# A change to a kernel

A Trainium2 kernel in raw Bass. Each change is traced through the code before it is run; then its result is given, and at the end why.

## The inputs

From the reference program:

~~~python
D_MODEL = 1024
BATCH = 1
SEQ = 256
DEPTH = 2
A_HEADS = 4
A_DK = 64
A_DV = 64
B_HEADS = 8
B_GROUPS = 2
B_HPG = B_HEADS // B_GROUPS
B_DH = 64
C_HEADS = 4
C_DH = 64
MIX_WIDTH = A_HEADS * A_DV + B_HEADS * B_DH + C_HEADS * C_DH
D_FF = 4 * D_MODEL
ROPE_THETA = 500000.0
ROT_DIM = B_DH // 4
EPS = 1e-6
NEG_BIG = -1e30
POS_BIG = 1e30
TINY = 1e-30
HGRN_CHUNK = 64
CMP_BLOCK = 32
CMP_STRIDE = 16
CMP_HIDDEN = 128
SEL_BLOCK = 64
SEL_TOPK = 16
WINDOW = 512
NSA_QBLOCK = 64
FOX_QBLOCK = 128
IN_SPLIT = (
    A_HEADS * A_DK, A_HEADS * A_DK, A_HEADS * A_DV, A_HEADS * A_DV,
    B_HEADS * B_DH,
    B_GROUPS * B_DH, B_GROUPS * B_DH,
    B_GROUPS * B_DH, B_GROUPS * B_DH,
    B_GROUPS * B_DH, B_GROUPS * B_DH,
    3 * B_HEADS,
    C_HEADS * C_DH, C_HEADS * C_DH, C_HEADS * C_DH, C_HEADS,
)
IN_WIDTH = sum(IN_SPLIT)
CTX_LEN = 256
GRID_W = 64
HALF = 0.5
D_FF_2 = 2816
N_ADA = 9
CONV_CH = 384
CONV_K = 31
N_HEADS = 8
Q_LORA = 384
KV_LORA = 256
QK_NOPE = 64
def setup_inputs(seed=0):
    out = dict(first_inputs(seed))
    for name, value in second_inputs(seed + 1).items():
        if name != "x":
            out[name + "_2"] = value
    return out
def setup_inputs(seed=0):
    import zlib
    import numpy as np
    out = dict(_drawn_inputs(seed))
    spreads = {}
    factors = {'norm1_g': 2.701,
     'hgrn_lb_logits': 4.128,
     'hgrn_onorm_g': 7.458,
     'nsa_qn_g': 8.0,
     'nsa_kn_g': 8.0,
     'nsa_cmp_pos': 8.0,
     'fox_qn_g': 8.0,
     'fox_kn_g': 8.0,
     'fox_fb': 54.104,
     'ctx_2': 8.0,
     'c_ctx_2': 3.484,
     'b_ada_2': 5.036,
     'g_ffn1_2': 8.0,
     'g_mix_2': 8.0,
     'b_dw_2': 63.257,
     'ln_g_conv_2': 64.0,
     'ln_b_conv_2': 64.0,
     'b_pw_conv_2': 50.68,
     'g_qnorm_2': 8.0,
     'w_uq_2': 4.855,
     'g_kvnorm_2': 8.0,
     'b_fourier_2': 57.067,
     'b_bgate_2': 41.358,
     'g_ffn2_2': 8.0,
     'g_final_2': 7.745}
    for name, (base, spread) in spreads.items():
        noise = np.random.default_rng([zlib.crc32(name.encode()), seed]).standard_normal(out[name].shape)
        drawn = base * np.exp(spread * noise) if base else spread * noise
        out[name] = jnp.asarray(drawn.astype(out[name].dtype))
    for name, factor in factors.items():
        out[name] = (out[name] * factor).astype(out[name].dtype)
    return out
~~~

## The kernel

This version passes the check below. Parts that the changes do not touch are left out, as marked.

~~~python
from contextlib import ExitStack
import itertools
import numpy as np
import concourse.bass as bass
from concourse import mybir
F32 = mybir.dt.float32
U32 = mybir.dt.uint32
F32R = mybir.dt.float32r
BF16 = mybir.dt.bfloat16
ALU = mybir.AluOpType
ACT = mybir.ActivationFunctionType
AX_X = mybir.AxisListType.X
P = 128
D = 1024
KT = D // P
T = 256
TT = T // P
DEPTH = 2
# ... lines 19 to 21 left out
DH = 64
# ... lines 23 to 25 left out
N_CMP = 15
# ... lines 27 to 29 left out
FF1 = 4 * D // P
FF2 = 22
# ... lines 32 to 37 left out
ROPE = 32
# ... lines 39 to 41 left out
COL_GROUP = 32
COL_GROUPS = 4
class Product:
    def __init__(self, chunk, group, n, tiles, split, split0, own, early, shift):
        self.early, self.shift = early, shift
        self.chunk, self.group, self.n, self.tiles, self.cpg = chunk, group, n, tiles, len(tiles)
        self.split, self.split0, self.own = split, split0, own
        self.both_early = (tiles[:2] == (8, 8) and split == (0, 1)) or (tiles == (8,) and split == (0,) and n > 10)
class Segment:
    def __init__(self, pattern, chunk, times, at):
        self.pattern, self.chunk, self.times, self.at = pattern, chunk, times, at
class Group:
    def __init__(self, m, at, i, per):
        self.m, self.at, self.i, self.per = m, at, i, per
# ... lines 56 to 59 left out
SLOTS = 4
SLOT_TILES = 8
# ... lines 62 to 73 left out
ADA_FROM = [0] + list(itertools.accumulate(ADA_QUADS))
# ... lines 75 to 78 left out
ALL_ROWS = 72 * DEPTH
ROWS_AT, ROW_STAGES = {}, (("ffn1", 0, FF2), ("ffn1_out", 0, KT), ("mrg_conv", 0, KT), ("mrg_four", 0, KT),
                           ("ffn2", 0, FF2), ("ffn2_out", 0, KT), ("ffn1", 1, FF2),
                           ("ffn1_out", 1, KT))
for name, l, n in ROW_STAGES:
    ROWS_AT[name, l] = sum(ADA_CHUNKS) + sum(x[2] for x in ROW_STAGES[:len(ROWS_AT)])
# ... lines 85 to 90 stand in the diff
def stream_plan():
    plan, chunk, group, split0 = {}, 0, 0, 0
    order = []
    for l in range(DEPTH):
        order += [("in_t", l, 18, (8,), (0,)), ("in_a", l, 7, (8, 8), ()), ("cmp", l, 1, (8,), ()),
                  ("ada", l, ADA_CHUNKS[l], (8,), ()), ("wo", l, 8, (8,), (0,)),
                  ("up", l, FF1, (8,), (0,)), ("down", l, 8, (8,) * 4, (0, 1, 2, 3))]
    for l in range(DEPTH):
        rows = (8,) if l == 0 else ()
        order += [("ffn1", l, FF2, (8, 8, 8), (0, 1)), ("ffn1_out", l, 8, (8, 8, 6, 8), (0, 1, 2)),
                  ("conv_in", l, CT, (8, 8), (0, 1)), ("lat_in", l, 10, (8,), (0,)),
                  ("uq", l, Q_TILES, (3,), ()), ("uk", l, QH // 2, (2,), ()), ("uv", l, 1, (8,), ()),
                  ("mrg_conv", l, 8, (8, 3) + rows, (0,)), ("mrg_four", l, 8, (8, 4) + rows, (0,)),
                  ("mrg_mla", l, 8, (8, 4), (0,)),
                  ("mix_out", l, 8, (8,), (0,)), ("ffn2", l, FF2, (8, 8) + rows, (0, 1)),
                  ("ffn2_out", l, 8, (8, 8, 6) + rows, (0, 1, 2))]
    for name, l, n, tiles, split in order:
        own = {"in_a": 1, "ffn1": 2, "ffn1_out": 3, "ffn2": 2, "ffn2_out": 3, "mrg_conv": 2,
               "mrg_four": 2}.get(name, len(tiles))
        early, shift = AHEAD.get((name, l), AHEAD.get(name, (1, 0)))
        plan[name, l] = Product(chunk, group, n, tiles, split, split0, own, early, shift)
        chunk += n * len(tiles)
# ... lines 113 to 119 left out
def segments():
    out, seen, pos = [], {}, 0
    for lin in PLAN.values():
        pattern = lin.tiles if len(set(lin.tiles)) > 1 else lin.tiles[:1]
        times = lin.n * lin.cpg // len(pattern)
# ... lines 125 to 140 left out
    at, out = 0, {}
# ... lines 142 to 223 left out
        for name, (at, n) in at_of.items():
# ... lines 225 to 229 left out
def pack_params(a):
    rows = {}
# ... lines 232 to 258 left out
        for name, (at, n) in at_of.items():
# ... lines 260 to 263 left out
def tiles(w):
# ... lines 265 to 273 left out
def pack_stream(a):
# ... lines 275 to 298 left out
    rows = np.concatenate([a["w_ada_2"][l].T.reshape(72, P, 8, P) for l in range(DEPTH)], 0)
# ... lines 300 to 356 left out
class Semaphores:
    def __init__(self, sem):
# ... lines 359 to 452 left out
        self.w_hi = sem("w_hi")
        self.w_lo = sem("w_lo")
        self.norm_value = sem("norm_value")
        self.norm_hi = sem("norm_hi")
        self.hid_lo = sem("hid_lo")
        self.split_normed = sem("split_normed")
        self.consts1 = sem("consts1")
        self.mix_hi = sem("mix_hi")
        self.mix_lo = sem("mix_lo")
        self.mrg_lo = sem("mrg_lo")
        self.branch_w = sem("branch_w")
        self.source_hi = sem("source_hi")
# ... lines 465 to 470 stand in the diff
        def sb(name, shape, dt=F32):
            at = free[0]
            free[0] += -(-4 * int(np.prod(shape[1:])) // 32) * 32
            assert free[0] <= nc.sbuf_usable_end, name
            return nc.alloc_sbuf_tensor_at(name, shape, dt, offset=at)
        def sem(name):
            return stack.enter_context(nc.semaphore(name))
        ring_at = free[0]
        ring = [sb(f"ring{n}", [P, SLOT_TILES * P]) for n in range(SLOTS)]
        w_lo = [nc.alloc_sbuf_tensor_at(f"w_lo{n}", [P, SLOT_TILES * P], F32R, offset=ring_at + 4 * SLOT_TILES * P * n)
# ... lines 481 to 494 stand in the diff
        mrg_hi = nc.alloc_sbuf_tensor_at("mrg_hi", [P, KT, 2 * T], F32R, offset=hid_at + 4 * 10 * 2 * T)
        mrg_lo = nc.alloc_sbuf_tensor_at("mrg_lo", [P, KT, 2 * T], F32R, offset=work_at + 4 * 4096)
        means_r = nc.alloc_sbuf_tensor_at("means_r", [P, 2, 2 * T], F32R, offset=work_at + 4 * 3072)
        con0 = sb("con0", [P, CONST_SETS[0][1]])
        con12 = sb("con12", [P, max(CONST_SETS[1][1], CONST_SETS[2][1] + 2 * D)])
        crow = con12[:, CONST_SETS[2][1]:CONST_SETS[2][1] + 2 * D]
        par0 = sb("par0", [P, PARAM_SETS[0][1]])
        par12 = sb("par12", [P, max(PARAM_SETS[1][1], PARAM_SETS[2][1])])
        mods = sb("mods", [P, DEPTH, 2 * 72])
        conds = sb("conds", [P, D])
        small = sb("small", [P, 405])
        sb("masks", [P, P])
        masks_at = free[0] - 4 * P
        mask_parts = nc.alloc_sbuf_tensor_at("mask_parts", [P, 2, P], BF16, offset=masks_at)
        ident_b, causal_b = mask_parts[:, 0, :], mask_parts[:, 1, :]
        sq = work[:, 4096:8192].rearrange("p (m t) -> p m t", t=2 * T)
        bank = [stack.enter_context(nc.psum_tensor(f"bank{b}", [P, 512], F32)) for b in range(8)]
# ... lines 512 to 525 left out
        limit = sum(x.n * x.cpg for x in PLAN.values()) if 2 in blocks else PLAN["ffn1", 0].chunk
# ... lines 527 to 548 left out
        (sm_b, pr_b, pt_b, rstd, lnb, fa_b, _, vtok_b, sg, kc, sga, mix_b, ada_row) = carve(
# ... lines 550 to 572 left out
        tmp2 = sm_b.rearrange("p (u t) -> p u t", u=2)
        tmp3 = pr_b.rearrange("p (u t) -> p u t", u=2)
# ... lines 575 to 591 left out
        used = [sem(f"used{s}") for s in range(SLOTS)]
        drained = [sem(f"drained{p}") for p in range(2)]
        s = Semaphores(sem)
        def turns(eng, lin, tail=0):
# ... lines 596 to 623 left out
        def slot_of(lin, g, c):
            return (lin.chunk + g.at * lin.cpg + c) % SLOTS
        def turn_of(lin, g, c):
            return (lin.chunk + g.at * lin.cpg + c) // SLOTS + g.i * (g.per * lin.cpg // SLOTS)
        def wait_weights(pe, lin, g, c):
            pe.wait_ge(landed[slot_of(lin, g, c)], (turn_of(lin, g, c) + 1) * 16)
        def split_number(lin, g, j):
            return lin.split0 + g.at * len(lin.split) + j + g.i * (g.per * len(lin.split))
        def split_high(act, lin, g, j):
# ... lines 633 to 635 left out
            slot = slot_of(lin, at, c)
            wait_weights(act, lin, at, c)
            w = lin.tiles[c] * P
            act.activation(w_hi[:, slot, 0:w], ring[slot][:, 0:w], ACT.Copy).then_inc(s.w_hi, 1)
        def wait_last(eng, lin):
            chunk = lin.chunk + (lin.n - 1) * lin.cpg + lin.own - 1
            eng.wait_ge(used[chunk % SLOTS], chunk // SLOTS + 1)
        def second_of(lin):
            if len(lin.split) > 1:
                return Group(0, 0, 0, period(lin.cpg)), lin.split[1]
            return Group(1, 1, 0, period(lin.cpg)), lin.split[0]
        def early_splits(split, eng, lin):
            for j in range(1, lin.early):
                split(eng, lin, Group(0, 0, 0, period(lin.cpg)), j)
        def split_low(eng, lin, g, j):
# ... lines 651 to 653 left out
            slot = slot_of(lin, at, c)
            number = split_number(lin, g, j)
            eng.wait_ge(s.w_hi, number + 1)
            w = lin.tiles[c] * P
            eng.tensor_tensor(w_lo[slot][:, 0:w], ring[slot][:, 0:w], w_hi[:, slot, 0:w].bitcast(F32),
                              ALU.subtract).then_inc(s.w_lo, 1)
        def first_split(split, eng, lin):
            split(eng, lin, Group(0, 0, 0, period(lin.cpg)), 0)
        def splits_ahead(split, eng, lin, g, following=None):
            for j in range(1, len(lin.split) + 1):
                split_ahead(split, eng, lin, g, j, following)
        def split_ahead(split, eng, lin, g, j, following=None):
# ... lines 666 to 674 left out
            elif following is not None and (at == 0 or at == 1 and not following.both_early and following.shift):
                split(eng, following, Group(0, 0, 0, period(following.cpg)), at)
        def wait_split(pe, lin, g, c):
            pe.wait_ge(s.w_lo, split_number(lin, g, lin.split.index(c)) + 1)
        def split_product(pe, lin, g, c, dst, wait_part, x_hi, x_lo, start=True, stop=True, order=None, by_row=False):
            wait_split(pe, lin, g, c)
            slot = slot_of(lin, g, c)
            order = order or range(lin.tiles[c])
            def low_pass(k):
                if g.at == 0:
                    wait_part(0, k)
                pe.matmul(dst, w_lo[slot][:, k * P:(k + 1) * P], x_hi(k), start=(start and k == order[0]), stop=False)
            def high_passes(k):
                high = w_hi[:, slot, k * P:(k + 1) * P]
                pe.matmul(dst, high, x_hi(k), start=False, stop=False)
                if g.at == 0:
                    wait_part(1, k)
                return pe.matmul(dst, high, x_lo(k), start=False, stop=(stop and k == order[-1]))
            if by_row and g.at == 0:
                for k in order:
                    low_pass(k)
                    mm = high_passes(k)
            else:
                for k in order:
                    low_pass(k)
# ... lines 700 to 705 stand in the diff
            return lambda k: hn_lo[:, k, 0:w]
        def parity(lin, g):
            return (lin.group + g.at) % 2
        def wait_banks(pe, lin, g):
            before = (lin.group + g.at) // 2 + g.i * (g.per // 2)
            if not (isinstance(before, int) and before == 0):
                pe.wait_ge(drained[parity(lin, g)], before)
        def wait_products(eng, lin, g):
            c = lin.own - 1
            eng.wait_ge(used[slot_of(lin, g, c)], turn_of(lin, g, c) + 1)
        def wait_drained(eng, lin, m):
            n = lin.group + m
            eng.wait_ge(drained[n % 2], n // 2 + 1)
# ... lines 719 to 745 left out
        def ada_pe(pe, l, t):
            for m in ada_started(l, t):
                h = [m < 4 * n for n in ADA_FROM[1:]].index(True)
                q, c = m // 4 - ADA_FROM[h], m % 4
                slot, turn = ada_chunk(m)
# ... lines 751 to 754 left out
                pe.wait_ge(landed[slot], (turn + 1) * 16)
                if m == 0:
                    pe.wait_ge(s.csilu, 1)
                for i in range(2):
                    k = 2 * c + i
                    rows = slice(k % COL_GROUPS * COL_GROUP, (k % COL_GROUPS + 1) * COL_GROUP)
# ... lines 761 to 763 left out
                mm.then_inc(used[slot], 1)
        def ada_act(act, l, t):
            for h in ada_done(l, t - 1):
                slot, turn = ada_chunk(4 * ADA_FROM[h + 1] - 1)
                act.wait_ge(used[slot], turn + 1)
# ... lines 769 to 771 left out
        def ada_dve(dve, l, t):
            for h in ada_done(l, t - 3):
                dve.wait_ge(s.ada_t, h + 1)
                quads, n = slice(ADA_FROM[h], ADA_FROM[h + 1]), 2 * ADA_QUADS[h]
                to = flat_mods.rearrange("p (q j c) -> p j q c", j=4, c=2)[:, :, quads, :]
# ... lines 777 to 782 left out
        def row_dot(dve, lin, g, c, to):
            slot = slot_of(lin, g, c)
# ... lines 785 to 788 left out
            dve.scalar_tensor_tensor(out=ring[slot][:, :], in0=ring[slot][:, :], scalar=1.0, in1=crow[:, D:2 * D],
                                     op0=ALU.mult, op1=ALU.mult, accum_out=to[:, 1:2]).then_inc(used[slot], 1)
# ... lines 791 to 797 left out
        def row_bias(dve, first, last):
            dve.drain()
            to = flat_mods[:, 2 * first:2 * last].rearrange("p (m c) -> p m c", c=2)
# ... lines 801 to 821 left out
        def norm_act(act, n, lin=None, before=None):
# ... lines 823 to 829 left out
            for c in range(w // T):
# ... lines 831 to 834 left out
                act.activation(rstd[:, t], lnb[:, t], ACT.Exp, scale=-0.5).then_inc(s.rstd, 1)
            if n < 2 * DEPTH:
                for k in range(KT):
                    act.wait_ge(s.norm_value, values_before(n) + k + 1)
                    act.activation(hn_hi[:, k, 0:w], sq[:, k, 0:w], ACT.Copy).then_inc(s.norm_hi, 1)
            elif is_split(n):
                l, which = divmod(n - 2 * DEPTH, 3)
                for k in range(KT):
# ... lines 843 to 847 left out
                    last.then_inc(s.norm_hi, 1)
# ... lines 849 to 866 left out
        def norm_low(dve, n, k):
            w = norm_width(n)
            dve.wait_ge(s.norm_hi, KT * n + k + 1)
# ... lines 870 to 875 left out
            last.then_inc(s.split_normed, 1)
# ... lines 877 to 904 left out
        def unit_scores(pe, x):
# ... lines 906 to 908 left out
            if x.kind == "cmp":
                for h in range(QH):
                    rows = slice(h % 2 * DH, h % 2 * DH + DH)
# ... lines 912 to 915 left out
            for hh in range(2):
                rows = slice(hh * DH, hh * DH + DH)
# ... lines 918 to 1083 left out
        def hg_pe(pe, l, k):
            for n in ([0] if k == SLOT_DIAG else []) + hg_step_at(k, 2):
# ... lines 1086 to 1093 left out
                for kt in range(2):
                    for tt in range(1 if far else TT):
                        for hh in range(2):
                            rows = slice(hh * DH, hh * DH + DH)
# ... lines 1098 to 1104 left out
        def hg_out_pe(pe, l):
            pe.wait_ge(s.hg_sc, (l + 1) * HG_STEPS)
            for kt in range(2):
                for hh in range(2):
                    rows, c0 = slice(hh * DH, hh * DH + DH), 128 + (2 * kt + hh) * DH
# ... lines 1110 to 1144 left out
        def hg_grow_dve(dve, l, n):
            dve.drain()
            if n == FAR:
# ... lines 1148 to 1155 left out
                dve.tensor_tensor(e[:, :, 0, :], e[:, :, 0, :], end(1), ALU.add).then_inc(s.hg_g, 1)
# ... lines 1157 to 1230 left out
        MIX_PARTS = (slice(0, 2), slice(2, 6), slice(6, 8))
        def mix_part(k):
            return 1 if k < 2 else 2 if k < 6 else 3
        def mix_high(act, l, part):
            rows = MIX_PARTS[part]
            act.activation(hn_hi[:, rows, 0:T], mixt[:, rows, :], ACT.Copy).then_inc(s.mix_hi, 1)
        def mix_low(dve, l, part):
            rows = MIX_PARTS[part]
            dve.wait_ge(s.mix_hi, 3 * l + part + 1)
            dve.tensor_tensor(hn_lo[:, rows, 0:T], mixt[:, rows, :], hn_hi[:, rows, 0:T].bitcast(F32),
                              ALU.subtract).then_inc(s.mix_lo, 1)
        def input_product(pe, lin, g, c, dst, norm, w):
            def wait_part(part, k):
                if c == 0:
                    pe.wait_ge((s.norm_hi, s.split_normed)[part], KT * norm + k + 1)
            split_product(pe, lin, g, c, dst, wait_part, normed_hi(w), normed_lo(w))
        def first_pair(pe, lin, n, w):
            at = [(Group(0, 0, 0, period(lin.cpg)), 0), second_of(lin)]
# ... lines 1249 to 1255 left out
            slot = [slot_of(lin, *at[c]) for c in range(2)]
            for c in range(2):
                pe.wait_ge(s.w_lo, lin.split0 + c + 1)
            for k in range(KT):
                pe.wait_ge(s.norm_hi, KT * n + k + 1)
                for c in range(2):
                    pe.matmul(dst[c], w_lo[slot[c]][:, k * P:(k + 1) * P], hn_hi[:, k, 0:w],
                              start=(k == 0), stop=False)
                    pe.matmul(dst[c], w_hi[:, slot[c], k * P:(k + 1) * P], hn_hi[:, k, 0:w], start=False, stop=False)
            for c in range(2):
                for k in range(KT):
                    if c == 0:
                        pe.wait_ge(s.split_normed, KT * n + k + 1)
                    mm = pe.matmul(dst[c], w_hi[:, slot[c], k * P:(k + 1) * P], hn_lo[:, k, 0:w],
                                   start=False, stop=(k == KT - 1))
                mm.then_inc(used[slot[c]], 1)
# ... lines 1272 to 1280 left out
        def hid_low(row):
            return hid_lo_a[:, row, :] if row < FF2 - 2 else hid_lo_b[:, row - FF2 + 2, :]
        def hidden_product(pe, lin, g, before, w):
            for c in range(lin.own):
                row = 8 * c
                split_product(pe, lin, g, c, bank[2 * parity(lin, g)][:, 0:w],
                              lambda part, k: pe.wait_ge(s.hid_lo, before + row + k + 1),
                              lambda k: hid_hi[:, row + k, 0:w], lambda k: hid_low(row + k)[:, 0:w],
                              start=(c == 0), stop=(c == lin.own - 1))
        def up_pe(pe, l):
# ... lines 1291 to 1299 stand in the diff
            which, part = divmod(m, 4)
            slot = slot_of(lin, g, c)
            if part == 0:
                pe.wait_ge(s.blocks, 2 * l + which + 1)
                if l:
                    pe.wait_ge(s.ada_out, 2 * l)
            wait_weights(pe, lin, g, c)
            for i in range(8):
                rows = slice(i % COL_GROUPS * COL_GROUP, (i % COL_GROUPS + 1) * COL_GROUP)
                mm = pe.matmul(bank[1 + 2 * which][rows, 0:P], bc_wide[:, which, 8 * part + i, :],
                               ring[slot][:, i * P:(i + 1) * P],
                               start=(part == 0 and i < COL_GROUPS), stop=(part == 3 and i >= COL_GROUPS))
            mm.then_inc(used[slot], 1)
# ... lines 1313 to 1316 left out
        def block1_pe(pe, l):
# ... lines 1318 to 1320 left out
            for m in range(lin.n):
                g = Group(m, m, 0, period(1))
                wait_banks(pe, lin, g)
                split_product(pe, lin, g, 0, bank[2 * parity(lin, g)][:, 0:T],
                              lambda part, k: pe.wait_ge((s.norm_hi, s.split_normed)[part], KT * 2 * l + k + 1),
                              normed_hi(T), normed_lo(T), by_row=True)
# ... lines 1327 to 1332 left out
            for m in range(lin.n):
# ... lines 1334 to 1338 left out
                for tt in range(TT):
                    q = slice(tt * P, (tt + 1) * P)
                    for k in range(KT):
                        mm = pe.matmul(bank[2 * parity(lin, g)][:, q], sq[:, k, q],
                                       ring[slot_of(lin, g, 0)][:, k * P:(k + 1) * P],
                                       start=(k == 0), stop=(k == KT - 1))
                mm.then_inc(used[slot_of(lin, g, 0)], 1)
# ... lines 1346 to 1394 left out
            for m in range(lin.n):
                g = Group(m, m, 0, period(1))
                wait_banks(pe, lin, g)
                split_product(pe, lin, g, 0, bank[2 * parity(lin, g)][:, 0:T],
                              lambda part, k: pe.wait_ge((s.mix_hi, s.mix_lo)[part], 3 * l + mix_part(k)),
                              normed_hi(T), normed_lo(T))
            up_pe(pe, l)
            lin = PLAN["down", l]
# ... lines 1403 to 1412 stand in the diff
            act.activation(cmp_row[:, which, :], bank[1 + 2 * which][:, 0:P], ACT.Copy).then_inc(s.cmp_row, 1)
        def row_gain(n, m):
            return param(f"norm{n % 2 + 1}@{n // 2}")[:, m:m + 1]
        def row_columns(n):
            return slice(n % 2 * T, (n % 2 + 1) * T)
        def row_high(act, n, m):
            act.activation(hn_hi[:, m, row_columns(n)], res[:, m, 0:T], ACT.Identity,
                           scale=row_gain(n, m)).then_inc(s.norm_hi, 1)
        def row_square(act, l, m):
            if m >= 2:
                act.wait_ge(s.squares, squares_before(2 * l + 1) + m - 1)
            act.activation(tmp3[:, m % 2, T:2 * T], res[:, m, 0:T], ACT.Square).then_inc(s.row_sq, 1)
# ... lines 1425 to 1431 left out
        def row_low(dve, n, m):
            dve.wait_ge(s.norm_hi, KT * n + m + 1)
            dve.scalar_tensor_tensor(out=hn_lo[:, m, row_columns(n)], in0=res[:, m, 0:T], scalar=row_gain(n, m),
                                     in1=hn_hi[:, m, row_columns(n)].bitcast(F32), op0=ALU.mult,
                                     op1=ALU.subtract).then_inc(s.split_normed, 1)
        def row_sum(dve, l, m):
            dve.wait_ge(s.row_sq, KT * l + m + 1)
            dve.tensor_tensor(sumsq[:, 0:T], sumsq[:, 0:T], tmp3[:, m % 2, T:2 * T], ALU.add).then_inc(s.squares, 1)
        def out_dve(dve, l):
# ... lines 1441 to 1444 left out
            for m in range(lin.n):
# ... lines 1446 to 1451 left out
                dve.tensor_tensor(res[:, m, 0:T], bank[2 * parity(lin, g)][:, 0:T], res[:, m, 0:T],
                                  ALU.add).then_inc(drained[parity(lin, g)], 1)
# ... lines 1454 to 1458 left out
        def late_act(act, l):
            act.wait_ge(s.mean_sq, streams_before(2 * l + 1) + 1)
            act.activation(lnb[:, 0:T], mean_bank(0), ACT.Ln, bias=eps_col)
            act.drain()
            act.activation(lnb[:, T:2 * T], lnb[:, 0:T], ACT.Exp, scale=-1.0).then_inc(s.rstd, 1)
        def input_rstd(act, l):
            act.wait_ge(s.mean_sq, streams_before(2 * l) + 1)
            act.activation(lnb[:, 0:T], mean_bank(0), ACT.Ln, bias=eps_col)
            act.drain()
            act.activation(rstd[:, 0:T], lnb[:, 0:T], ACT.Exp, scale=-0.5).then_inc(s.rstd, 1)
        def block1_act(act, l):
# ... lines 1470 to 1491 left out
            act.activation(sq_b, proj_b[:, 4 * T:14 * T], ACT.Square).then_inc(s.hn_sq, 1)
            wait_all_drained(act, lin)
            lin = PLAN["in_a", l]
            for m in range(lin.n):
                g = Group(m, m, 0, period(2))
                wait_products(act, lin, g)
                act.activation(vtok[:, :, m * P:(m + 1) * P],
                               bank[2 * parity(lin, g)][:, 0:T].rearrange("p (t c) -> p t c", t=TT),
                               ACT.Copy).then_inc(drained[parity(lin, g)], 1)
# ... lines 1501 to 1523 left out
            act.activation(ee, bank[6][:, :], ACT.Square).then_inc(s.hg_osq, 1)
# ... lines 1525 to 1534 left out
            act.activation(krot, bank[4][:, 0:2 * N_CMP], ACT.Square).then_inc(s.kc_sq, 1)
# ... lines 1536 to 1556 left out
                act.dma_start(res[:, :, T:2 * T], ctx_cm).then_inc(s.ctx_in, 16)
            if l == DEPTH - 1 and 2 in blocks:
                act.wait_ge(s.split_normed, KT * 2 * DEPTH)
                act.dma_start(con12[:, 0:CONST_SETS[2][1]], consts[2]).then_inc(s.consts2, 16)
                act.dma_start(par12[:, 0:PARAM_SETS[2][1]], params[2]).then_inc(s.consts2, 16)
                act.dma_start(crow, params[3]).then_inc(s.crow_in, 16)
# ... lines 1563 to 1575 stand in the diff
                        late_act(act, l)
            lin = PLAN["down", l]
            if l < DEPTH - 1:
                following = after_down(l)
                for m in range(lin.n):
                    splits_ahead(split_high, act, lin, Group(m, m, 0, period(lin.cpg)), following)
# ... lines 1582 to 1596 left out
        def input_scaled(dve, l, m):
# ... lines 1598 to 1602 left out
            dve.tensor_tensor(proj[:, m, :], bank[2 * parity(lin, g)][:, 0:T], rstd[:, 0:T],
                              ALU.mult).then_inc(drained[parity(lin, g)], 1)
        def square(dve, k, c0, c1):
            dve.tensor_tensor(pr_b[:, c0:c1], res[:, k, c0:c1], res[:, k, c0:c1], ALU.mult)
            dve.drain()
            return dve.tensor_tensor(sumsq[:, c0:c1], sumsq[:, c0:c1], pr_b[:, c0:c1], ALU.add)
# ... lines 1609 to 1613 left out
        def down_to_residual(dve, l, context=False):
# ... lines 1615 to 1617 left out
            dve.drain()
            dve.wait_ge(s.rstd, streams_before(2 * l + 1) + 1)
            for m in range(lin.n):
                g = Group(m, m, 0, period(lin.cpg))
                q = parity(lin, g)
                split_following(dve, lin, g, following)
# ... lines 1624 to 1631 stand in the diff
                if context and not is_last(g):
                    square(dve, g.m, T, 2 * T)
                dve.drain()
                if is_last(g):
                    for c in range(2 if context else 1):
                        square_last(dve, c)
# ... lines 1638 to 1648 left out
        def bounds_dve(dve):
# ... lines 1650 to 1655 left out
            dve.tensor_tensor(lb_u[:, 0:2], lb[:, 0:2], lb[:, 2:4], ALU.add)
# ... lines 1657 to 1663 left out
            dve.tensor_tensor(lb_t[:, 2:4], lb[:, 0:2], lb[:, 2:4], ALU.add)
# ... lines 1665 to 1667 left out
            dve.tensor_scalar(lb_u[:, 0:4], lb_t[:, 0:4], -1.0, 1.0, ALU.mult, ALU.add)
            dve.drain()
        def key_rotation_dve(dve, l, g, straight, turned):
# ... lines 1671 to 1677 left out
            dve.tensor_tensor(kd[:, g, :, :], kd[:, g, :, :], tmp, ALU.add).then_inc(s.rope, 1)
            dve.drain()
        def block1_dve(dve, l):
# ... lines 1681 to 1726 left out
            for u in range(2):
# ... lines 1728 to 1731 left out
                dve.tensor_tensor(qr[:, 2 * u:2 * u + 2, :], qr[:, 2 * u:2 * u + 2, :], tmp,
                                  ALU.add).then_inc(s.rope, 1)
# ... lines 1734 to 1757 left out
            dve.tensor_tensor(kcb, kcb, krot, ALU.add).then_inc(s.kc_done, 1)
            mix_low(dve, l, 0)
            attention_dve(dve, l, units_block1(l))
            first_split(split_low, dve, PLAN["wo", l])
            mix_low(dve, l, 1)
            mix_low(dve, l, 2)
# ... lines 1764 to 1776 stand in the diff
            if last:
                dve.wait_ge(s.ctx_in, 16)
                if 2 in blocks:
                    dve.wait_ge(s.consts2, 32)
                    dve.drain()
# ... lines 1782 to 1785 left out
        def block1_pool(pool, l):
# ... lines 1787 to 1795 left out
            for w in range(2):
                wait_drained(pool, PLAN["in_t", l], 14 + w)
                for g in range(2):
                    rows = slice(g * DH, g * DH + DH)
                    for h in range(2):
                        src = proj[rows, 14 + w, 16 * h:16 * h + 16 * N_CMP].rearrange("p (n l) -> p l n", l=16)
                        add = pos[rows, w, 16 * h:16 * h + 16].unsqueeze(2).broadcast_to([DH, 16, N_CMP])
                        last = pool.tensor_tensor(bc[rows, w, 16 * h:16 * h + 16, g, :], src, add, ALU.add)
# ... lines 1804 to 1934 left out
        def gated_add(dve, l, lin, which, w, following, w_next):
# ... lines 1936 to 1939 left out
            for g in turns(dve, lin, tail=2):
# ... lines 1941 to 1945 left out
                if is_last(g):
                    for c in range(w // T):
# ... lines 1948 to 1951 left out
                        if c == w // T - 1:
                            last.then_inc(drained[parity(lin, g)], 1)
# ... lines 1954 to 1961 left out
                last.then_inc(drained[parity(lin, g)], 1)
# ... lines 1963 to 1988 left out
        def ffn_act(act, l, which):
# ... lines 1990 to 1995 left out
            for g, prev in turns_behind(act, lin):
                if g is not None:
                    split_ahead(split_high, act, lin, g, 1, out)
                if prev is not None:
                    q = parity(lin, prev)
                    act.wait_ge(used[slot_of(lin, prev, 0)], turn_of(lin, prev, 0) + 1)
# ... lines 2002 to 2014 left out
        def ffn_dve(dve, l, which):
# ... lines 2016 to 2020 left out
            for g, prev in turns_behind(dve, lin):
                if g is not None:
                    split_ahead(split_low, dve, lin, g, 1, out)
                if prev is not None:
                    wait_products(dve, lin, prev)
                    dve.wait_ge(s.silu, prev.m + (before + 1))
                    q = parity(lin, prev)
                    dve.tensor_tensor(tmp3[:, q, 0:w], bank[2 * q + 1][:, 0:w], tmp2[:, q, 0:w],
                                      ALU.mult).then_inc(drained[q], 1)
# ... lines 2030 to 2123 left out
        def branch_pe(pe, l, b, g):
# ... lines 2125 to 2129 left out
            slot, dst = slot_of(lin, g, 1), bank[2 * parity(lin, g)][:, 0:w]
# ... lines 2131 to 2141 left out
            mm.then_inc(used[slot], 1)
        def branch_weights(pool, l, b, m):
            lin = PLAN[BRANCHES[b][0], l]
            g, w = Group(m, m, 0, period(lin.cpg)), BRANCHES[b][1] * P
            slot = slot_of(lin, g, 1)
# ... lines 2147 to 2203 left out
        def branch_act(act, l, b, g):
# ... lines 2205 to 2209 left out
            act.wait_ge(used[slot_of(lin, g, 0)], turn_of(lin, g, 0) + 1)
# ... lines 2211 to 2215 left out
        def branch_dve(dve, l, b, g):
# ... lines 2217 to 2231 left out
            if b == 0:
                one.then_inc(drained[q], 1)
            else:
                dve.drain()
                dve.tensor_tensor(mrg[:, g.m, 0:w], mrg[:, g.m, 0:w], tmp4[q][:, 0:w],
                                  ALU.add).then_inc(drained[q], 1)
# ... lines 2238 to 2246 left out
        def key_pair(copy, eng, l, m, *how):
# ... lines 2248 to 2252 left out
            last.then_inc(drained[parity(lin, g)], 1)
        def block2_pe(pe, l):
# ... lines 2255 to 2270 left out
            for m in range(lin.n):
# ... lines 2272 to 2277 left out
                mm.then_inc(used[slot_of(lin, g, 0)], 1)
# ... lines 2279 to 2290 left out
            for m in range(lin.n):
# ... lines 2292 to 2297 left out
                mm.then_inc(used[slot_of(lin, g, 0)], 1)
# ... lines 2299 to 2306 left out
            for g in turns(pe, lin):
# ... lines 2308 to 2319 left out
                mm.then_inc(used[slot_of(lin, g, 0)], 1)
# ... lines 2321 to 2338 left out
            for g in turns(pe, lin):
                wait_banks(pe, lin, g)
                split_product(pe, lin, g, 0, bank[2 * parity(lin, g)][:, 0:w],
                              lambda part, k: pe.wait_ge(s.mrg_lo, KT * l + k + 1),
                              lambda k: mrg_hi[:, k, 0:w], lambda k: mrg_lo[:, k, 0:w], by_row=True)
            ffn_pe(pe, l, 2)
        def block2_act(act, l):
# ... lines 2346 to 2357 left out
            for g in range(lin.n):
# ... lines 2359 to 2362 left out
                act.activation(z[:, g.m, 0:wg], bank[2 * parity(lin, g)][:, 0:wg],
                               ACT.Copy).then_inc(drained[parity(lin, g)], 1)
                if g.m == 5:
                    act.drain()
                    act.activation(q2[:, 3:6, 0:w], z[:, 3:6, 0:w], ACT.Square)
                    act.activation(q2[:, 6:8, :], z[:, 0:2, :], ACT.Square).then_inc(s.c_sq, 1)
# ... lines 2369 to 2371 left out
            for m in range(lin.n):
# ... lines 2373 to 2385 left out
                last.then_inc(drained[parity(lin, g)], 1)
# ... lines 2387 to 2389 left out
            act.activation(cvq[:, :, 0:w], cvo[:, :, 0:w], ACT.Square).then_inc(s.ln_sq, 1)
# ... lines 2391 to 2438 left out
        def block2_dve(dve, l):
# ... lines 2440 to 2445 left out
            for g in turns(dve, lin, tail=2):
# ... lines 2447 to 2449 left out
                dve.tensor_tensor(cvp[:, g.m, 0:seqs(l), PAD:PAD + T], both(bank[2 * parity(lin, g)], w),
                                  both(tmp2[:, parity(lin, g), :], w), ALU.mult).then_inc(drained[parity(lin, g)], 1)
# ... lines 2452 to 2478 left out
            dve.tensor_tensor(z[:, 2, 0:T], z[:, 2, 0:T], tmp3[:, 0, 0:T], ALU.add).then_inc(s.kr_done, 1)
            dve.drain()
            for u in range(ROPE_TILES):
# ... lines 2482 to 2485 left out
                for j in range(ROPES):
                    rows = slice(ROPE * j, ROPE * (j + 1))
# ... lines 2488 to 2525 left out
        def _(sp):
            sp.dma_start(res[:, 0:KT // 2, 0:T], x_cm[:, 0:KT // 2, :]).then_inc(s.x_in, 16)
            for seg in SEGMENTS:
# ... lines 2529 to 2533 left out
                def load(k, at, i):
                    for c, w in enumerate(seg.pattern):
                        chunk = seg.chunk + at * n_pat + c
                        slot, turn = chunk % SLOTS, chunk // SLOTS + i * (per * n_pat // SLOTS)
                        if not (isinstance(turn, int) and turn == 0):
                            sp.wait_ge(used[slot], turn)
# ... lines 2540 to 2544 left out
                        sp.dma_start(ring[slot][:, 0:w * P], streams[w][number]).then_inc(landed[slot], 16)
# ... lines 2546 to 2617 left out
        def _(pool):
# ... lines 2619 to 2621 left out
            if 2 in blocks:
                for l in range(DEPTH):
                    pad_pool(pool, l)
                    if seqs(l) > 1:
                        pool.wait_ge(s.w_lo, PLAN["lat_in", l].split0)
# ... lines 2627 to 2649 left out
~~~

## The check

Each version is built for the chip and then run in the instruction-level simulator with its race detector on. The run must end, and the outputs must be finite and agree with the reference within bounds. A version can fail by a data race, a semaphore race, a deadlock, NaN or inf, wrong values, a read of memory that it has not written, or a refusal by the build. The simulator fills memory that was never written with NaN and refuses most reads of bytes that still belong to an earlier tile.

## Change 1, to the kernel above

~~~diff
--- before.py
+++ after.py
@@ -85,6 +85,7 @@
 assert ROWS_AT["ffn1_out", 1] + KT - 2 == ALL_ROWS
 FIRST_ROWS = 5
 VALUES_AT = 6
+UP_PITCH = FF2 * 2 + 4608 // T
 AHEAD = {"in_t": (3, 1), "up": (3, 1), "down": (2, 1), ("ffn1", 0): (2, 0), ("ffn2", 0): (2, 0), ("conv_in", 0): (2, 0),
          ("ffn1", 1): (2, 0), ("conv_in", 1): (2, 0), ("ffn2", 1): (3, 1),
          ("ffn2_out", 1): (2, 1)}
@@ -465,6 +466,7 @@
         self.source_lo = sem("source_lo")
         self.up_v = sem("up_v")
         self.up_lo = sem("up_lo")
+        self.up_sum = sem("up_sum")
 def kernel_program(nc, streams, consts, params, x_cm, ctx_cm, out_cm, blocks=(1, 2)):
     with ExitStack() as stack:
         free = [-(-nc.sbuf_base // 32) * 32]
@@ -481,14 +483,14 @@
                 for n in range(SLOTS)]
         w_hi = sb("w_hi", [P, SLOTS, SLOT_TILES * P], F32R)
         res = sb("res", [P, KT, 2 * T])
-        hn_hi = sb("hn_hi", [P, KT, 2 * T], F32R)
-        hn_lo = sb("hn_lo", [P, KT, 2 * T], F32R)
+        hn_both = sb("hn_both", [P, 2, KT, 2 * T], F32R)
+        hn_hi, hn_lo = hn_both[:, 0, :, :], hn_both[:, 1, :, :]
         hid = sb("hid", [P, FF2 * 2 * T])
         hid_at = free[0] - 4 * FF2 * 2 * T
         work_at = free[0]
         work = sb("work", [P, 14336])
-        up_hi = nc.alloc_sbuf_tensor_at("up_hi", [P, FF1, T], F32R, offset=hid_at)
-        up_lo = nc.alloc_sbuf_tensor_at("up_lo", [P, FF1, T], F32R, offset=work_at + 4 * 4608)
+        up_both = nc.alloc_sbuf_tensor_at("up_both", [P, 2, UP_PITCH, T], F32R, offset=hid_at)
+        up_hi, up_lo = up_both[:, 0, 0:FF1, :], up_both[:, 1, 0:FF1, :]
         hid_hi = nc.alloc_sbuf_tensor_at("hid_hi", [P, FF2, 2 * T], F32R, offset=hid_at)
         hid_lo_a = nc.alloc_sbuf_tensor_at("hid_lo_a", [P, FF2 - 2, 2 * T], F32R, offset=work_at + 4 * 4096)
         hid_lo_b = nc.alloc_sbuf_tensor_at("hid_lo_b", [P, 2, 2 * T], F32R, offset=work_at + 4 * 2048)
@@ -700,6 +702,31 @@
                 for k in order:
                     mm = high_passes(k)
             mm.then_inc(used[slot_of(lin, g, c)], 1)
+        def joined_product(pe, lin, g, c, wait_part, x_hi, x_both, start=True, stop=True, half=0):
+            wait_split(pe, lin, g, c)
+            slot, to = slot_of(lin, g, c), bank[2 * parity(lin, g) + half]
+            rows = lin.tiles[c]
+            def low_pass(k):
+                if g.at == 0:
+                    wait_part(0, k)
+                return pe.matmul(to[:, 0:T], w_lo[slot][:, k * P:(k + 1) * P], x_hi(k), start=False, stop=False)
+            def high_pass(k):
+                if g.at == 0:
+                    wait_part(1, k)
+                return pe.matmul(to.rearrange("p (u t) -> p u t", u=2), w_hi[:, slot, k * P:(k + 1) * P], x_both(k),
+                                 start=(start and k == 0), stop=(stop and k == rows - 1))
+            high_pass(0)
+            if g.at == 0:
+                low_pass(0)
+                for k in range(1, rows):
+                    low_pass(k)
+                    mm = high_pass(k)
+            else:
+                for k in range(rows):
+                    low_pass(k)
+                for k in range(1, rows):
+                    mm = high_pass(k)
+            mm.then_inc(used[slot], 1)
         def normed_hi(w):
             return lambda k: hn_hi[:, k, 0:w]
         def normed_lo(w):
@@ -1291,9 +1318,9 @@
             lin, n = PLAN["up", l], 2 * l + 1
             for g in turns(pe, lin):
                 wait_banks(pe, lin, g)
-                split_product(pe, lin, g, 0, bank[2 * parity(lin, g)][:, 0:T],
-                              lambda part, k: pe.wait_ge((s.norm_hi, s.split_normed)[part], KT * n + k + 1),
-                              lambda k: hn_hi[:, k, T:2 * T], lambda k: hn_lo[:, k, T:2 * T], by_row=True)
+                joined_product(pe, lin, g, 0,
+                               lambda part, k: pe.wait_ge((s.norm_hi, s.split_normed)[part], KT * n + k + 1),
+                               lambda k: hn_hi[:, k, T:2 * T], lambda k: hn_both[:, :, k, T:2 * T])
                 if isinstance(g.m, int) and g.m == 1:
                     norm_pe(pe, n)
         def compress_pe(pe, l, m, lin, g, c):
@@ -1403,10 +1430,10 @@
             for g in turns(pe, lin):
                 wait_banks(pe, lin, g)
                 for c in range(lin.cpg):
-                    split_product(pe, lin, g, c, bank[2 * parity(lin, g)][:, 0:T],
-                                  lambda part, k: pe.wait_ge(s.up_lo, FF1 * l + 8 * c + k + 1),
-                                  lambda k: up_hi[:, 8 * c + k, :], lambda k: up_lo[:, 8 * c + k, :],
-                                  start=(c == 0), stop=(c == lin.cpg - 1))
+                    joined_product(pe, lin, g, c,
+                                   lambda part, k: pe.wait_ge(s.up_lo, FF1 * l + 8 * c + k + 1),
+                                   lambda k: up_hi[:, 8 * c + k, :], lambda k: up_both[:, :, 8 * c + k, :],
+                                   start=(c == 0), stop=(c == lin.cpg - 1))
         def compress_row(act, l, which, lin, g, c):
             slot = slot_of(lin, g, c)
             act.wait_ge(used[slot], turn_of(lin, g, c) + 1)
@@ -1563,13 +1590,14 @@
             lin = PLAN["up", l]
             for g, prev in turns_behind(act, lin):
                 if prev is not None:
-                    wait_products(act, lin, prev)
+                    act.wait_ge(s.up_sum, prev.m + (FF1 * l + 1))
                     q = parity(lin, prev)
-                    act.activation(tmp2[:, q, 0:T], bank[2 * q][:, 0:T], ACT.Relu).then_inc(drained[q], 1)
+                    act.activation(tmp2[:, q, T:2 * T], tmp2[:, q, 0:T], ACT.Relu).then_inc(drained[q], 1)
                     act.drain()
                     if not (isinstance(prev.m, int) and prev.m < 2):
                         act.wait_ge(s.up_lo, prev.m + (FF1 * l - 1))
-                    act.activation(tmp3[:, q, 0:T], tmp2[:, q, 0:T], ACT.Square).then_inc(s.up_v, 1)
+                    act.activation(tmp3[:, q, 0:T], tmp2[:, q, T:2 * T], ACT.Square)
+                    act.activation(up_hi[:, prev.m, :], tmp2[:, q, T:2 * T], ACT.Square).then_inc(s.up_v, 1)
                 if g is not None:
                     splits_ahead(split_high, act, lin, g, PLAN["down", l])
                     if isinstance(g.m, int) and g.m == 3:
@@ -1624,8 +1652,10 @@
                 if l < DEPTH - 1 and g.m:
                     row_low(dve, 2 * l + 2, g.m - 1)
                 wait_products(dve, lin, g)
-                dve.tensor_tensor(tmp2[:, q, 0:T], bank[2 * q][:, 0:T], lnb[:, T:2 * T],
-                                  ALU.mult).then_inc(drained[q], 1)
+                dve.tensor_reduce(tmp2[:, q, 0:T], bank[2 * q].rearrange("p (u t) -> p t u", u=2), AX_X,
+                                  ALU.add).then_inc(drained[q], 1)
+                dve.drain()
+                dve.tensor_tensor(tmp2[:, q, 0:T], tmp2[:, q, 0:T], lnb[:, T:2 * T], ALU.mult)
                 dve.drain()
                 dve.tensor_tensor(res[:, g.m, 0:T], tmp2[:, q, 0:T], res[:, g.m, 0:T],
                                   ALU.add).then_inc(s.res_row, 1)
@@ -1764,13 +1794,16 @@
             out_dve(dve, l)
             lin = PLAN["up", l]
             for g, prev in turns_behind(dve, lin):
+                if prev is not None:
+                    q = parity(lin, prev)
+                    wait_products(dve, lin, prev)
+                    dve.tensor_reduce(tmp2[:, q, 0:T], bank[2 * q].rearrange("p (u t) -> p t u", u=2), AX_X,
+                                      ALU.add).then_inc(s.up_sum, 1)
                 if g is not None:
                     splits_ahead(split_low, dve, lin, g, PLAN["down", l])
                 if prev is not None:
                     q = parity(lin, prev)
                     dve.wait_ge(s.up_v, prev.m + (FF1 * l + 1))
-                    dve.tensor_copy(up_hi[:, prev.m, :], tmp3[:, q, 0:T])
-                    dve.drain()
                     dve.tensor_tensor(up_lo[:, prev.m, :], tmp3[:, q, 0:T], up_hi[:, prev.m, :].bitcast(F32),
                                       ALU.subtract).then_inc(s.up_lo, 1)
             last = l == DEPTH - 1
~~~

### Trace

1. The hunks, in order.
- `UP_PITCH = FF2 * 2 + 4608 // T` = 44 + 18 = 62.
- New semaphore `up_sum`.
- `hn_hi`, `hn_lo` become halves of `hn_both` [P,2,8,512]; `up_hi`, `up_lo` become halves of `up_both` [P,2,62,256] at `hid_at`.
- New `joined_product`: high pass writes all 512 columns of `bank[2*parity]`, low pass columns 0:256.
- `up_pe` and the "down" loop call it.
- ACT "up" loop: waits on `up_sum`, Relu `tmp2[:,q,0:T]` to `tmp2[:,q,T:2T]`, two Squares, the second into `up_hi` with `up_v`.
- `down_to_residual`: `tensor_reduce` from the bank into `tmp2[:,q,0:T]`, drain, in-place multiply.
- DVE "up" loop: `wait_products`, `tensor_reduce` with `up_sum`; the `tensor_copy` into `up_hi` and the drain after it go.

2. Addresses. `hn_both` is 2·8·512·4 = 32768 bytes, the sum of the two old tensors, in the same order. `hid` is 11264 floats = 44 rows of T, and `work_at` follows directly. Half 1 of `up_both` starts at 62·256 = 15872 floats = 11264 + 4608, the old `up_lo` address. The tensor ends at 31744 floats; `hid` plus `work` end at 25600. The excess lies over `con0` and later tensors, but rows used stop at 62 + 32 = 94 rows = 24064 floats. The later tensors' sizes are left out; whether `alloc_sbuf_tensor_at` checks the end against the limit is not printed.

3. Matmul operands. `hn_both[:, :, k, T:2T]` is [128,2,256] with step 4096; `up_both[:, :, row, :]` has step 15872, below the 32768 that the Trainium skill (SBUF — State Buffer) gives as overflowing the 16-bit step. Both steps stay inside the tensor's row. The output is 512 fp32, one bank.

4. Written-bits. `high_pass(0)` comes first with `start`, clears the bank and writes all 512 columns; low passes have `start=False` and add into 0:256. For "down", c = 1..3 have `start` false and add. With rows = 8 `mm` is always `high_pass(7)`. Columns 0:256 hold (w_hi + w_lo)·x_hi, columns 256:512 w_hi·x_lo; the reduce over u gives the old three terms. At `g.at == 0`, `high_pass(0)` waits `split_normed` ≥ 8n+1, which `row_low` raises only after `norm_hi`. Both halves are written by then.

5. Bank use. "up" now fills columns 256:512 of banks 0 and 2. `norm_pe` at m = 1 writes `mean_bank(0)`, whose definition is left out.

6. Bank release in "up", l = 0. DVE's reduce of group m increments `up_sum` to m+1; ACT waits for m+1 (m = 0: 1; m = 31: 32; l = 1 starts at 33) and its Relu increments `drained[q]`. PE's group m+2 waits on it, so the bank is rewritten after the reduce. One increment per group, as before.

7. Does reduce(m+2) overwrite `tmp2[:,q,0:T]` before Relu(m) has read it? It waits `wait_products` for m+2, which follows `wait_banks` on Relu(m)'s `drained`. That chain closes it.

8. Does Relu(m+2) overwrite `tmp2[:,q,T:2T]` before the Squares of m have read it? ACT's order: Relu(m), drain, Square, Square, Relu(m+1), drain, Squares, Relu(m+2). The `act.drain()` of trip m+1 lies between.

9. `tmp3[:,q,0:T]`. The write of trip m still waits `up_lo` ≥ m−1, the subtraction of m−2. The first Square now has no increment; DVE waits `up_v` ≥ m+1, raised by the next ACT instruction, which does not touch `tmp3`. The Trainium skill (PSUM — Partial Sum Buffer) states that ScalarE's queue is strict FIFO and that an attached increment fires on completion. The passing code prints this form in `block2_act`: two Squares into `q2`, `c_sq` on the second only. That supports the order without proving it for the detector; a small risk remains.

10. `up_hi` on ACT. An activation writing F32R is already printed in `row_high` and `mix_high`. DVE's subtraction reads it after `up_v`; PE reads it after `up_lo` ≥ 8c+k+1. Earlier contents of `hid`: DVE used to write there, ACT does now. For l = 1 the readers are PE's "down" matmuls of l = 0, ahead in PE order of the "up" products that `up_sum` follows. Other `hid` aliases in block 1 are left out; any user finished on DVE precedes the reduce that ACT waits on.

11. Removed block: the copy and `dve.drain()`. The drain ordered the copy before the subtraction; both are replaced by `up_v`. DVE's trip is now reduce(m), `split_low`, subtract(m): writes to `tmp2`, `w_lo`, `up_lo`, no overlap. Successive reduces alternate q. In `down_to_residual` the leading `dve.drain()` separates them. Does down's first reduce hit `tmp2[:,q,0:T]` under Relu(30) or Relu(31)? DVE has already waited `up_v` ≥ 32.

12. First touches of `tmp2`. DVE now writes the first half and ACT the second half, which "up" did not use before. `tmp2` is `sm_b`, used by the attention code that is left out. On DVE `out_dve` waits for the "wo" products, which wait on `mix_hi` and `mix_lo`, the attention results. The printed row helpers use `tmp3[:, m % 2, T:2T]`, not `tmp2`. Nothing printed keeps live data there.

13. Deadlock? `turns_behind` is left out; taken as g = t, prev = t−1. ACT trip t: wait `up_sum`(t−1), then `split_high` ahead. DVE trip t: wait PE(t−1), reduce, `split_low` waiting on `w_hi` from ACT trip t, wait `up_v`(t−1). The reduce precedes `split_low`, so ACT is fed before DVE blocks. PE(t−1) needs its split from a trip before t (the old ACT also waited PE(t−1) before its trip-t splits, and DVE's matching splits came no later) and `drained` from Relu(t−3). `late_act` at g.m = 3 needs `norm_pe` after group 1, on PE already. No cycle.

14. Down epilogue. Reduce, drain, in-place multiply, drain, add. The reduce has one PSUM input, fp32, [128,256,2] reduced on X to [128,256]. `drained[q]` fires on the only bank read. The reduce overwrites `tmp2[:,q,0:T]`, read by the add two groups earlier, with the per-trip `dve.drain()` between. `lnb` stays behind the `rstd` wait. The row scale is linear and applies after the sum.

15. Weighing. No printed line gives a certain fault. Possible ones: the unsignalled Square into `tmp3`, the oversized `up_both`, the 3-D float32r matmul at build, unseen users of the upper bank halves. The riskiest new access is DVE's read of `tmp3[:, q, 0:T]`, closed by `dve.wait_ge(s.up_v, prev.m + (FF1 * l + 1))` on the following Square. The forecast is a pass, with a data race and a build refusal as the next candidates.

Verdict before the run: it passes the check (chance of passing: 71 in 100).

### Result

The version passed the check. It also gave the right result on a Trainium2 chip.

## Why change 1 passed

A near version read memory that it had not written, or went out of bounds:

~~~text
RuntimeError: Attempt to read data for sbuf tensor hn_both_61 (id: 18) accessed memory that's potentially conflicting with
  - hn_hi_59 (line 477, 
~~~

From that version to this one (the hunks that bear on the fault; one other is left out):

~~~diff
--- before.py
+++ after.py
@@ -484,14 +484,12 @@
         w_hi = sb("w_hi", [P, SLOTS, SLOT_TILES * P], F32R)
         res = sb("res", [P, KT, 2 * T])
-        hn_hi = sb("hn_hi", [P, KT, 2 * T], F32R)
-        hn_lo = sb("hn_lo", [P, KT, 2 * T], F32R)
-        hn_both = nc.alloc_sbuf_tensor_at("hn_both", [P, 2, KT, 2 * T], F32R, offset=free[0] - 4 * 2 * KT * 2 * T)
+        hn_both = sb("hn_both", [P, 2, KT, 2 * T], F32R)
+        hn_hi, hn_lo = hn_both[:, 0, :, :], hn_both[:, 1, :, :]
         hid = sb("hid", [P, FF2 * 2 * T])
         hid_at = free[0] - 4 * FF2 * 2 * T
         work_at = free[0]
         work = sb("work", [P, 14336])
-        up_hi = nc.alloc_sbuf_tensor_at("up_hi", [P, FF1, T], F32R, offset=hid_at)
         up_both = nc.alloc_sbuf_tensor_at("up_both", [P, 2, UP_PITCH, T], F32R, offset=hid_at)
-        up_lo = nc.alloc_sbuf_tensor_at("up_lo", [P, FF1, T], F32R, offset=work_at + 4 * 4608)
+        up_hi, up_lo = up_both[:, 0, 0:FF1, :], up_both[:, 1, 0:FF1, :]
         hid_hi = nc.alloc_sbuf_tensor_at("hid_hi", [P, FF2, 2 * T], F32R, offset=hid_at)
         hid_lo_a = nc.alloc_sbuf_tensor_at("hid_lo_a", [P, FF2 - 2, 2 * T], F32R, offset=work_at + 4 * 4096)
~~~

The joined high pass reads both halves of the activation in one operand, `hn_both[:, :, k, T:2 * T]`. The deciding rule comes from the message and the check: the simulator refuses most reads through one tensor of bytes that still belong to another tensor at the same address.

The near version kept `hn_hi = sb("hn_hi", ...)` and `hn_lo = sb("hn_lo", ...)` and laid a third tensor over them with `alloc_sbuf_tensor_at("hn_both", ..., offset=free[0] - 4 * 2 * KT * 2 * T)`. That is 32768 bytes, exactly the two tensors, so the addresses were right. But `row_high` wrote under the name `hn_hi` and nothing wrote under `hn_both`. The message names that pair, `hn_both_61` against `hn_hi_59`; the reader is likely the first `high_pass` in `up_pe`.

The passing version closes it with `hn_hi, hn_lo = hn_both[:, 0, :, :], hn_both[:, 1, :, :]`: writers and the joined reader use one tensor. `up_hi, up_lo = up_both[:, 0, 0:FF1, :], up_both[:, 1, 0:FF1, :]` does the same for "down"; the near version would likely have failed there next (not run). Other aliases, such as `w_lo` over `ring`, pass because `split_low` writes under `w_lo` before PE reads it. In the printed hunks the near version's addresses equal those of the passing version; one hunk is left out, and no chip run of the near version is shown.

The trace in hindsight. Steps 1 and 4 carried the forecast: the halves are views of one tensor, written before `high_pass(0)`. The trace never tested under which name those bytes are written, the risk the near version hit; step 15 named the `tmp3` read as riskiest instead. The counts hold: 62, 15872, 31744 against 25600, 24064.

The pass settles the four doubts of step 15: the unsignalled Square into `tmp3`, the oversized `up_both`, the 3-D float32r matmul, and the upper halves of banks 0 and 2. Steps 2, 5, 10, 12 and 13 rested on left-out lines; step 13 assumed the form of `turns_behind`, and step 9 leaned partly on a similar form in `block2_act`.

To carry over. When a change reads two adjacent SBUF buffers through one wider operand, check that the writers write through views of that same tensor. A new tensor placed at the same offset has the right addresses, yet the simulator refuses most reads of it until the bytes are written under its name.
